# A change to a kernel

A Trainium2 kernel in raw Bass. Each change is traced through the code before it is run; then its result is given, and at the end why.

## The inputs

From the reference program:

~~~python
D_MODEL = 1024
BATCH = 1
SEQ = 128
DEPTH = 2
DEC_BATCH = 1
DEC_SEQ = 128
PAST_LEN = 128
GRID_W = 64
HEAD_DIM = 64
ROPE_THETA = 10000.0
ROPE_FREQS = HEAD_DIM // 4
Q_BLOCK = 128
RMS_EPS = 1e-6
N_EVEN = (DEPTH + 1) // 2
N_ODD = DEPTH // 2
A_Q_HEADS = 8
A_KV_HEADS = 2
A_GROUP = A_Q_HEADS // A_KV_HEADS
B_HEADS = 4
B_V_DIM = 2 * HEAD_DIM
A_Q_W = A_Q_HEADS * HEAD_DIM
A_KV_W = A_KV_HEADS * HEAD_DIM
B_QK_W = B_HEADS * 2 * HEAD_DIM
B_V_W = B_HEADS * B_V_DIM
AB_IN = A_Q_W + 2 * A_KV_W + 2 * B_QK_W + B_V_W
AB_OUT = A_Q_W + B_V_W
AB_SPLITS = (A_Q_W, A_Q_W + A_KV_W, A_Q_W + 2 * A_KV_W, A_Q_W + 2 * A_KV_W + B_QK_W,
             A_Q_W + 2 * A_KV_W + 2 * B_QK_W)
C_HEADS = 16
C_WIDTH = C_HEADS * HEAD_DIM
NA_ROWS = 8
NA_COLS = 16
N_EXPERTS = 16
N_GROUPS = 4
EXPERTS_PER_GROUP = N_EXPERTS // N_GROUPS
TOP_K = 2
D_EXPERT = 1024
kernel_name = 'hybrid_diffusion_prefix_step'
F32 = jnp.float32
~~~

The reference program's inputs, by name, type and shape:

~~~text
x_prompt: float32 [1, 128, 1024]
x_sample: float32 [1, 128, 1024]
cache_a_k: float32 [1, 1, 128, 2, 64]
cache_a_v: float32 [1, 1, 128, 2, 64]
cache_b_k: float32 [1, 1, 128, 4, 2, 64]
cache_b_v: float32 [1, 1, 128, 4, 128]
cache_c_k: float32 [1, 1, 128, 16, 64]
cache_c_v: float32 [1, 1, 128, 16, 64]
c: float32 [1, 1024]
c_ctx: float32 [1024]
w_mod: float32 [2, 1024, 6144]
b_mod: float32 [2, 6144]
norm_mix: float32 [2, 1024]
norm_ffn: float32 [2, 1024]
w_in_ab: float32 [1, 1024, 2304]
w_out_ab: float32 [1, 1024, 1024]
a_q_norm: float32 [1, 64]
a_k_norm: float32 [1, 64]
b_q_norm: float32 [1, 64]
b_k_norm: float32 [1, 64]
lam_q1: float32 [1, 64]
lam_k1: float32 [1, 64]
lam_q2: float32 [1, 64]
lam_k2: float32 [1, 64]
b_subln: float32 [1, 128]
w_in_c: float32 [1, 1024, 3072]
w_out_c: float32 [1, 1024, 1024]
c_q_norm: float32 [1, 64]
c_k_norm: float32 [1, 64]
c_rpb: float32 [1, 16, 15, 31]
w_router: float32 [1024, 16]
b_router: float32 [16]
w_gate: float32 [2, 16, 1024, 1024]
w_up: float32 [2, 16, 1024, 1024]
w_down: float32 [2, 16, 1024, 1024]
~~~

## The kernel

This version passes the check below. Parts that the changes do not touch are left out, as marked.

~~~python
import numpy as np
import concourse.bass as bass
from concourse import mybir
from contextlib import ExitStack
F32 = mybir.dt.float32
I32 = mybir.dt.int32
ALU = mybir.AluOpType
ACT = mybir.ActivationFunctionType
AX = mybir.AxisListType
D = 1024
P = 128
DC = D // P
TT = 2
LAYERS = 2
HD = 64
GRID_W = 64
# ... lines 17 to 21 left out
NE, NG, EG = 16, 4, 4
NA_COLS = 16
LAM_INIT = 0.2
MASKED = -1.0e30
UC = 512
SLOTS = 6
CAP = 64
ROUNDS_MAX = TT * P // CAP
PAIRS = NE // 2
MOE_UNITS = 12
GC = 4 * UC
AHEAD = 4
OUTSIDE = AHEAD + 7
SHIFT = 5
LAST_PIECES = [(6, 0, 2), (6, 2, 4), (8, 0, 2), (8, 2, 4), (10, 0, 2), (10, 2, 3), (10, 3, 4)]
# ... lines 37 to 43 stand in the diff
    _at += _n
NCONST = _at
NFIRST = CONST["upper"][0]
def constants():
    c = np.zeros((P, NCONST), np.float32)
    def block(name):
        at, n = CONST[name]
        return c[:, at:at + n]
    row, lane = np.arange(P)[:, None], np.arange(P)[None, :]
    block("ident")[:] = row == lane
# ... lines 54 to 59 stand in the diff
    block("mhalf")[:] = -0.5
    col = np.arange(P) % GRID_W
    first = np.clip(col - NA_COLS // 2, 0, GRID_W - NA_COLS)
    inside = (col[None, :] >= first[:, None]) & (col[None, :] < first[:, None] + NA_COLS)
    block("neg")[:] = np.where(inside, 0.0, MASKED)
    block("low4")[:] = (np.arange(4)[None, :] < np.arange(4)[:, None]).reshape(1, 16)
    freq = 10000.0 ** (-np.arange(16, dtype=np.float32) / np.float32(16))
    for half, pos in enumerate((np.arange(P) // GRID_W, np.arange(P) % GRID_W)):
        angle = pos.astype(np.float32)[:, None] * freq.astype(np.float32)[None, :]
        for part, sign in ((0, -1.0), (1, 1.0)):
            at = half * 32 + part * 16
            block("cos")[:, at:at + 16] = np.cos(angle)
            block("ssin")[:, at:at + 16] = sign * np.sin(angle)
    block("before")[:] = -1.0 - CAP * np.repeat(np.arange(ROUNDS_MAX), NE)[None, :]
    block("thr")[:] = CAP * np.arange(1, ROUNDS_MAX)[None, :]
# ... lines 75 to 89 left out
FILL = {
    0: {"front": [("in", 0, 1), ("hT", 0, 0), ("in", 1, 1), ("in", 2, 1), ("in", 3, 1)],
# ... lines 92 to 103 left out
        7: [("hT", 1, 1), ("wo", 0, 0), ("rt", 1), ("hk", 1), ("wo", 1, 0), ("rc",), ("xT",), ("mod", 1, 1, 2),
            ("rt", 0), ("hT", 1, 0), ("mod", 1, 1, 3), ("hk", 0), ("pos",), ("nextT", 1)]},
    1: {"front": [("in", 0, 1), ("hT", 0, 0), ("in", 1, 1), ("in", 2, 1), ("in", 3, 1)],
# ... lines 107 to 117 left out
        7: [("hT", 1, 1), ("wo", 0, 0), ("hk", 1), ("wo", 1, 0), ("rt", 1), ("xT",),
            ("rt", 0), ("hT", 1, 0), ("hk", 0), ("pos",)]}}
def banks_of(l, item):
# ... lines 121 to 129 left out
    if kind == "hT":
        return [("hT", l) + rest + (h,) for h in range(2)]
# ... lines 132 to 205 left out
def build(nc, a):
    ctx = ExitStack()
    with ctx:
        def sb(name, shape, dt=F32):
            return ctx.enter_context(nc.sbuf_tensor(name, shape, dt))
        def sem(name):
            return ctx.enter_context(nc.semaphore(name))
# ... lines 213 to 217 left out
        hT = sb("hT", [P, DC, TT * P])
# ... lines 219 to 230 left out
        early = sb("early", [P, UC])
# ... lines 232 to 247 left out
        chosen = sb("chosen", [P, TT, NE])
        gate = sb("gate", [P, TT, NE])
        st2 = sb("st2", [P, 4])
        cnt = sb("cnt", [P, 4])
        cnt8 = sb("cnt8", [P, TT * NG])
        wr0 = cmp[:, 128:256].rearrange("p (c e) -> p c e", c=DC)
        rounds = sb("rounds", [P, 1], I32)
        slot_of = sb("slot_of", [P, TT, NE])
        SLOT_COLS = ROUNDS_MAX * NE + 2
        slot_t = sb("slot_t", [P, TT, SLOT_COLS])
        gate_t = sb("gate_t", [P, TT, SLOT_COLS])
        bank = [ctx.enter_context(nc.psum_tensor(f"bank{i}", [P, 512], F32)) for i in range(8)]
        sums_bank = bank[0]
        def K(name):
            at, n = CONST[name]
            return const[:, at:at + n]
        lamv = early[:, 0:256].rearrange("p (i d) -> p i d", i=4)
        lamw = early[:, 256:384].rearrange("p (i d) -> p i d", i=2)
        subg = early[:, 384:512]
        qkv = [work[:, 3072 * t:3072 * (t + 1)] for t in range(TT)]
# ... lines 268 to 284 left out
        def kept_rows(e, c, j):
# ... lines 286 to 288 left out
            return (gbuf[:, 2 + j, :], gbuf[:, j, :], tmp[:, j, :], (early, m4)[j][:, :])[c]
        y = work[:, 1024:3072].rearrange("p (t d) -> p t d", t=2)
        hT_flat = hT[:, :, :].rearrange("p c n -> p (c n)")
        hgT = hT_flat[:, 0:1024].rearrange("p (c s) -> p c s", c=8)
# ... lines 293 to 299 left out
        def htok(t):
            return work[:, 12288 - D * t:13312 - D * t]
        pick = work[:, 13312:13568].rearrange("p (t s) -> p t s", t=2)
# ... lines 303 to 308 left out
        moe_used = [sem(f"moe_used{l}") for l in range(LAYERS)]
        moe_ld = [[sem(f"moe_loaded{l}_{i}") for i in range(SLOTS)] for l in range(LAYERS)]
        last_ld = [[sem(f"last_loaded{l}_{i}") for i in range(len(LAST_PIECES))] for l in range(LAYERS)]
        ahead_ld = [[sem(f"ahead_loaded{l}_{e}") for e in range(2)] for l in range(LAYERS)]
        ld_first, ld_const, ld_vec, ld_gb, ld_small, ld_router = (
            sem(n) for n in ("ld_first_const", "ld_const", "ld_vec", "ld_gate_bias", "ld_small", "ld_router"))
        ld_x = [sem(f"ld_x{t}") for t in range(TT)]
        ld_cache = [sem(f"ld_cache{l}") for l in range(LAYERS)]
# ... lines 317 to 319 left out
        out_kv = [sem(f"out_kv{l}") for l in range(LAYERS)]
# ... lines 321 to 324 left out
        gate_spread = [sem(f"gate_spread{t}") for t in range(TT)]
        gates_out = sem("gates_out")
        gate_rows = nc.dram_tensor("gate_rows", (LAYERS, TT, D), F32, kind="Internal").ap()
# ... lines 328 to 332 left out
        chunk_ready = {"act": sem("chunk_modulated_act"), "dve": sem("chunk_modulated_dve")}
        power_asked, power_taken = sem("power_asked"), sem("power_taken")
        ssq_ready, xn_ready, x_ready = sem("ssq_ready"), sem("xn_ready"), sem("x_ready")
        copied, squares, normed, bias_masked = sem("qkv_copied"), sem("squares"), sem("qk_normed"), sem("bias_masked")
        max_ready, shared, o_ready = (sem(n) for n in ("max_ready", "probs_shared", "o_ready"))
        prompt_scored = sem("prompt_scored")
        router_scaled = sem("router_scaled")
        logit_max, mask_ready, rounds_ready = (sem(n) for n in ("logit_max", "mask_ready", "rounds_ready"))
# ... lines 341 to 347 stand in the diff
        powers = {}
        for l in range(LAYERS):
            n = SQUARED[l] // HD
            powers["norm", l, 0, 1], powers["norm", l, 0, 0] = ss[:, 1:2], ss[:, 0:1]
            powers["qk", l, 1], powers["qk", l, 0] = hss[:, 32:32 + n], hss[:, 0:n]
            if l == 0:
                powers["sub", 0, 1], powers["sub", 0, 0] = hss[:, 32:36], hss[:, 32:36]
            powers["norm", l, 1, 1], powers["norm", l, 1, 0] = ss[:, 1:2], ss[:, 0:1]
# ... lines 356 to 362 left out
        one, other = ("modT", 0, 0), ("hT", 0, 0, 1, 1)
# ... lines 364 to 377 left out
        mods_used = {u: i + 1 for i, u in enumerate(u for l in range(LAYERS) for u in released(l) if u[0] == "mod")}
        unit_no = {u: i for i, u in enumerate(units)}
        free_order = [[u for u in released(l) if u != APART] for l in range(LAYERS)]
        place, MOE_RING = {}, []
        for l in range(LAYERS):
            first = list(range(SLOTS)) if l == 0 else [MOE_RING[0][(i - OUTSIDE) % SLOTS] for i in range(SLOTS)]
            mine = ring_units(l)
            assert sorted(mine) == sorted(free_order[l])
            for i, u in enumerate(mine):
                place[u] = first[i] if i < SLOTS else place[free_order[l][i - SLOTS]]
# ... lines 388 to 392 left out
        projected = [("qkv", l, u, t) for l in range(LAYERS)
# ... lines 394 to 402 left out
        def used(n, k):
            if isinstance(n, int):
# ... lines 405 to 420 left out
        def last_bank(t, u):
            return bank[2 + 2 * t + u]
        def bank_of(name):
            return bank[1 + (number[name] + SHIFT) % 7]
# ... lines 425 to 438 left out
        block = ctx.enter_context(nc.Block())
        @block.sync
        def _(sp):
# ... lines 442 to 449 left out
            def experts(l):
                m = M[l]
                def load(k, at, to, loaded):
# ... lines 453 to 456 left out
                    sp.dma_start(to, flat_w.rearrange(order, h=2, p=P)[half]).then_inc(loaded, 16)
# ... lines 458 to 469 left out
                def load_quarter(e):
                    src = quarter_of(a["w_gate"], e, 0, "(p h r) -> h p r")
                    sp.dma_start(last_quarter(e), src).then_inc(m["quarters_loaded"], 16)
                def load_halves(n, k, turn_of):
                    w, h, order = (a["w_down"], 1, "(h p r) -> h p r") if k else (a["w_gate"], 0, "(p h r) -> h p r")
                    for half in range(2):
                        for e in range(2):
# ... lines 477 to 479 left out
                            if half == 0:
                                sp.wait_ge(m["rows_used"], turn_of)
# ... lines 482 to 484 left out
                def load_where_kept():
                    sp.wait_ge(M[l]["kept_used"], 1)
                    src = a["w_up"][l].rearrange("e k n -> (e k n)")[2 * D * D:3 * D * D].rearrange("(p h r) -> h p r", h=2, p=P)[1]
                    for c in range(4):
                        for j in range(2):
                            at = D * c + UC * j
                            sp.dma_start(kept_rows(1, c, j), src[:, at:at + UC]).then_inc(M[l]["kept_loaded1"], 16)
# ... lines 492 to 508 left out
                def load_first(k):
                    slot = moe_slot(l, k)
                    sp.wait_ge(*read_at(free_order[l][k - SLOTS]))
                    if l == 1 and k < 2:
# ... lines 513 to 515 left out
                        sp.dma_start(flat[slot][:, 3 * D:4 * D], src).then_inc(m["half_loaded0"], 16)
# ... lines 517 to 552 left out
                sp.wait_ge(filled, fill(("hT", l, 1, 0, 1)))
# ... lines 554 to 619 left out
        def _(pool):
            pool.memset(cond[:, :, :], 0.0).then_inc(cleared, 1)
            pool.memset(gates[:, :, :], 0.0).then_inc(cleared, 1)
            def power(*which):
                v = powers[which]
                pool.wait_ge(power_asked, list(powers).index(which) + 1)
                pool.tensor_tensor(v, v, K("mhalf")[:, 0:v.shape[1]], ALU.pow).then_inc(power_taken, 1)
# ... lines 627 to 698 left out
        def _(pe):
# ... lines 700 to 747 left out
            def norm(l, kind, t):
# ... lines 749 to 756 left out
            def project(l, u, t):
# ... lines 758 to 764 left out
                first = (u, t) == (0, 1)
                for h in range(2):
                    if not first:
                        pe.wait_ge(*emptied_by(("hT", l, 0, t, h)))
                for i in range(DC):
# ... lines 770 to 772 left out
                    elif first:
                        pe.wait_ge(*emptied_by(("hT", l, 0, t, (i + 1) % 2)))
# ... lines 775 to 860 left out
            def logits(l, t):
# ... lines 862 to 865 left out
                for c in range(DC):
                    if c % 4 == 0:
                        pe.wait_ge(*emptied_by(("hT", l, 1, 1, c // 4) if t else ("xT", l, c // 4)))
                    ins = pe.matmul(b[:, 0:NE], hT[:, c, t * P:(t + 1) * P], (wr if t else wr0)[:, c, :], start=c == 0, stop=c == DC - 1)
# ... lines 870 to 872 left out
            def token_rows(l, t):
                for h in range(2):
                    if (l, t, h) == (1, 0, 1):
                        keep_busy(4)
                    pe.wait_ge(*emptied_by(("hT", l, 1, t, h)))
                    transposes(("hk", l, t, h), [hT[:, 4 * h + i, t * P:(t + 1) * P] for i in range(4)])
            def shift_logits(l):
# ... lines 880 to 882 left out
                for c in range(DC):
                    ins = pe.matmul(b[:, 0:NE], modc[:, l, 2, 0, c:c + 1].to_broadcast([P, P]), wr[:, c, :], start=c == 0, stop=c == DC - 1)
# ... lines 885 to 892 left out
            def positions(l):
# ... lines 894 to 898 left out
                pe.matmul(b[:, 0:16], K("upper"), chosen[:, 0, :], start=True, stop=True)
                pe.matmul(b[:, 16:32], K("upper"), chosen[:, 1, :], start=True, stop=False)
                pe.matmul(b[:, 16:32], K("ones"), chosen[:, 0, :], start=False, stop=True).then_inc(filled, 1)
                b = bank_free(("count", l))
                pe.matmul(b[:, 0:16], K("ones"), chosen[:, 0, :], start=True, stop=False)
                pe.matmul(b[:, 0:16], K("ones"), chosen[:, 1, :], start=False, stop=True).then_inc(filled, 1)
            def meanwhile(l, point):
                job = {"in": project, "modT": mod_transposed, "wo": out_project, "rt": logits, "hk": token_rows,
                       "oT": outputs_transposed, "hT": norm, "T": heads_transposed, "pos": positions}
# ... lines 908 to 930 left out
            def experts(l):
                m = M[l]
                def gather(n, halves=(0, 1)):
                    first = isinstance(n, int) and n == 0
                    pe.wait_ge(m["picked"], n + 1)
                    for h in halves:
                        if not first:
                            pe.wait_ge(m["gate_taken"], 2 * n + h - 1)
                        for c in range(4):
                            for t in range(TT):
# ... lines 941 to 946 stand in the diff
                        pe.wait_ge(m[f"yd{h}_ready"], n)
                        for t in (1, 0):
                            pe.matmul(bank[4 + 2 * t + h][:, :], GT[:, t, :], yd[:, h * UC:(h + 1) * UC],
                                      start=True, stop=True).then_inc(m["scattered"], 1)
                def product(n, k, banks, lhs, ready, half_done=None):
                    early = isinstance(n, int)
                    turn_of = [ring_turn(n, k + e) if early else k + e - OUTSIDE for e in range(2)]
                    apart = [early and ((n, k) == (0, SLOTS + 2) or (n, k, e) == (1, SLOTS, 0)) for e in range(2)]
                    slots = [None if o is None else moe_slot(l, o) for o in turn_of]
                    h = k // 2 % 2
                    for e in range(2):
                        if apart[e]:
                            pe.wait_ge(m["kept_loaded1" if n else f"kept_loaded{e}"], 128 * (n + 1))
                        elif slots[e] is None:
                            pe.wait_ge(ahead_ld[l][e], 16 * (n + 1) + (16 if (n, k) == (2, SLOTS + 2) else 0))
                        else:
                            pe.wait_ge(moe_ld[l][slots[e]], (0 if early else 32 * n) + 16 * (1 + turn_of[e] // SLOTS))
                    def weights(e, c, j):
                        if l == 1 and early and (n, k, c) == (0, 0, 3):
                            return last_quarter(e)[:, j * UC:(j + 1) * UC]
# ... lines 967 to 980 stand in the diff
                                ins = pe.matmul(bank[banks[j]][64 * e:64 * e + 64, :], lhs[:, 4 * h + c, 64 * e:64 * e + 64],
                                                weights(e, c, j),
                                                start=(h, c) == (0, 0), stop=(h, c) == (1, 3), tile_position=(0, 64 * e))
                                if (j, c) == (1, 3) and slots[e] is not None:
                                    ins.then_inc(moe_used[l], 1)
                        if early and (n, k, j) == (0, SLOTS + 2, 1):
                            ins.then_inc(m["kept_used"], 1)
                        if early and (n, k, j) in ((0, SLOTS, 1), (1, 4, 1), (2, 0, 1)):
                            ins.then_inc(m["up_done"], 1)
                        if by_halves and (j, c) == (1, 1):
                            ins.then_inc(m["rows_used"], 1)
                        if half_done and (j, c) == (0, 3):
                            ins.then_inc(half_done, 1)
                def last_product(n, k, banks, lhs, half_done):
                    h = k // 2 % 2
                    slots = [moe_slot(l, k + e - OUTSIDE) for e in range(2)]
                    for i, (unit, c0, c1) in enumerate(LAST_PIECES):
                        if unit != k:
                            continue
                        pe.wait_ge(last_ld[l][i], 32)
                        for j in range(2):
                            for c in range(c0, c1):
                                for e in range(2):
                                    ins = pe.matmul(bank[banks[j]][64 * e:64 * e + 64, :], lhs[:, 4 * h + c, 64 * e:64 * e + 64],
# ... lines 1005 to 1010 left out
                def expert_gate_rows(t):
                    pe.wait_ge(gates_taken, 2 * l + 2)
                    for u in range(2):
                        i = 4 + 2 * u + t
                        pe.matmul(bank[4 + 2 * t + u][:, :], K("selg")[:, i:i + 1].to_broadcast([P, P]), gates[:, l, :],
                                  start=True, stop=True).then_inc(m["gates_spread"], 1)
                def last_scatter():
                    for t in (1, 0):
                        for h in range(2):
                            pe.wait_ge(m["yd_gated"], 3 - 2 * t + h)
# ... lines 1021 to 1024 left out
                def hidden_transposed(n, h):
                    pe.wait_ge(m["hid_done"], 2 * n + h + 1)
                    for c in range(4):
                        ins = pe.transpose(bank[4 + h][:, c * P:(c + 1) * P], quarter(hid, h, c), K("ident"))
                    ins.then_inc(m["ht_done"], 1)
                last = number["modT", 1, 1] if l == 0 else number["count", 1]
                before, behind = ([jobs[k][0] for k in range(last - 6, last + 1) if (bank_of(jobs[k][0]) is bank[1]) == first] for first in (True, False))
                pe.wait_ge(*emptied_by(before[0]))
                for t in range(TT):
# ... lines 1034 to 1036 left out
                def gates_transposed(n):
                    pe.wait_ge(m["gates_picked"], n + 1)
                    for t in range(TT):
                        ins = pe.transpose(bank[3][:, t * P:(t + 1) * P], gpick[:, t, :], K("ident"))
                    ins.then_inc(m["gt_done"], 1)
                def pair(n, final=False):
# ... lines 1043 to 1048 left out
                    product(n, 0, (0, 1), hgT, m["hg_ready"])
                    if isinstance(n, int) and n == 0:
# ... lines 1051 to 1057 left out
                    product(n, 2, (0, 1), hgT, m["hg_ready"], m["gate_half"])
                    pe.wait_ge(m["gt_ready"], n + 1)
                    product(n, 4, (2, 3), hgT, m["hg_ready"])
                    if final:
                        last_product(n, 6, (2, 3), hgT, m["up_half"])
                        pe.wait_ge(m["gates_ready"], 4)
                    else:
                        product(n, 6, (2, 3), hgT, m["hg_ready"], m["up_half"])
                    if not (isinstance(n, int) and n == 0):
# ... lines 1067 to 1071 left out
                    if final:
                        pe.wait_ge(m["ht_ready"], 2 * n + 1)
                        last_product(n, 8, (6, 7), hidT, None)
                        pe.wait_ge(m["ht_ready"], 2 * n + 2)
# ... lines 1076 to 1110 left out
        def _(act):
# ... lines 1112 to 1117 left out
            def mod(l, group):
# ... lines 1119 to 1123 left out
                act.activation(m4[:, :], sums_bank[:, :], ACT.Copy).then_inc(mod_emptied, 1)
            def norm(l, kind, t):
# ... lines 1126 to 1149 left out
            def rows_transposed(l):
                name = ("xT", l, 0)
                act.wait_ge(filled, fill(name))
                act.activation(hT[:, 0:4, 0:P], bank_of(name)[:, :].rearrange("p (c q) -> p c q", c=4), ACT.Copy).then_inc(emptied["act"], 1)
            def router(l, t):
                act.wait_ge(logit_max, TT * l + 2 - t)
# ... lines 1156 to 1158 left out
            def token_rows(l, t):
                act.wait_ge(out_kv[l], 64 if l == 0 else 32)
                for h in range(2):
                    name = ("hk", l, t, h)
                    act.wait_ge(filled, fill(name))
                    act.activation(htok(t)[:, h * UC:(h + 1) * UC], bank_of(name)[:, :], ACT.Copy).then_inc(emptied["act"], 1)
            def project(l, u, t):
                name, n, m = ("qkv", l, u, t), unit_cols(("in", l, u)), squared_cols(l, u)
                b = bank_of(name)
                act.wait_ge(filled, fill(name))
                ins = act.activation(qkv[t][:, u * UC:u * UC + n], b[:, 0:n], ACT.Copy)
# ... lines 1170 to 1175 left out
            def heads_transposed(l, t):
                own = P * t
                for i in range(2 + K_JOBS[l, t]):
                    name = ("T", l, t, i)
                    act.wait_ge(filled, fill(name))
                    src = bank_of(name)[:, :].rearrange("p (c q) -> p c q", c=4)
# ... lines 1182 to 1186 left out
                    elif i == 2:
                        for kv in range(2):
                            for half in range(2):
                                ins = act.activation(KT[64 * half:64 * half + 64, kv, 0:own + P],
                                                     bank_of(name)[64 * kv:64 * kv + 64, 0:own + P], ACT.Copy)
                        ins.then_inc(emptied["act"], 1)
                        continue
# ... lines 1194 to 1196 left out
                    act.activation(dst, src, ACT.Copy).then_inc(emptied["act"], 1)
            def exps(l, j):
# ... lines 1199 to 1204 left out
                for e in range(2):
                    for i in range(2):
                        h = 2 * e + i
                        ins = act.activation(PR[:, j % 2, h, 0:nk], bank_of(("S", l, t, b, e))[:, i * nk:(i + 1) * nk], ACT.Exp,
                                             bias=nm[:, j % 2, h:h + 1], scale=SCALE, accum_out=rs[:, j % 2, h:h + 1])
                    ins.then_inc(emptied["act"], 1)
            def probs_transposed(l, j):
# ... lines 1212 to 1214 left out
                for k in range(pt_jobs(l, t, b)):
                    name = ("PT", l, t, b, k)
                    act.wait_ge(filled, fill(name))
                    act.activation(PTs[:, j % 2, k * per:(k + 1) * per, :],
                                   bank_of(name)[:, 0:per * P].rearrange("p (c q) -> p c q", c=per),
                                   ACT.Copy).then_inc(emptied["act"], 1)
            def outputs_transposed(l, t):
                act.wait_ge(filled, fill(("oT", 0, t)))
                act.activation(oT(0, t, 4, 4), bank_of(("oT", 0, t))[:, :], ACT.Copy).then_inc(emptied["act"], 1)
            def meanwhile(l, point):
                for item in FILL[l].get(point, []):
# ... lines 1226 to 1229 left out
                    elif item[0] in ("oT", "hT") or item[0] == "T" and l == 1:
                        {"oT": outputs_transposed, "hT": modulate, "T": heads_transposed}[item[0]](l, *item[1:])
            def attention(l):
# ... lines 1233 to 1238 left out
                for j in range(TURNS):
                    probs_transposed(l, j)
                    if j == 6:
                        norm(l, 1, 1)
                    if (l, j) == (0, 1):
                        heads_transposed(0, 0)
                    if j + 2 < TURNS:
                        exps(l, j + 2)
                    meanwhile(l, (j,))
                    if j + 1 < TURNS:
                        meanwhile(l, j)
            def experts(l):
# ... lines 1251 to 1258 stand in the diff
                    act.wait_ge(m["ht_done"], 2 * n + h + 1)
                    act.activation(hidT[:, 4 * h:4 * h + 4, :], bank[4 + h][:, :].rearrange("p (c s) -> p c s", c=4),
                                   ACT.Copy).then_inc(m["ht_ready"], 1)
                def sigmoid(n, h):
                    if h == 0:
                        act.wait_ge(m["gate_half"], n + 1)
                    else:
                        act.wait_ge(moe_used[l], used(n, 3))
                    act.activation(sg[:, h * UC:(h + 1) * UC], bank[h][:, :], ACT.Sigmoid).then_inc(m["sig_done"], 1)
                def pair(n, final=False):
                    act.wait_ge(m["gt_done"], n + 1)
                    act.activation(GT[:, :, :], bank[3][:, 0:2 * P].rearrange("p (t q) -> p t q", t=2),
                                   ACT.Copy).then_inc(m["gt_ready"], 1)
                    if final:
                        for i, (t, u) in enumerate(((1, 0), (1, 1), (0, 0), (0, 1))):
                            act.wait_ge(m["gates_spread"], i + 1)
                            act.activation(gbuf[:, 2 * t + u, :], bank[4 + 2 * t + u][:, :], ACT.Copy).then_inc(m["gates_ready"], 1)
# ... lines 1276 to 1278 left out
                    if not final:
                        gathered(n + 1)
                    hidden_transposed(n, 1)
                    if not final:
                        act.wait_ge(moe_used[l], used(n, 11))
                        act.activation(yd[:, UC:2 * UC], bank[7][:, :], ACT.Copy).then_inc(m["yd1_ready"], 1)
                gathered(0)
# ... lines 1286 to 1295 left out
            for l in range(LAYERS):
                norm(l, 0, 1)
# ... lines 1298 to 1300 left out
                norm(l, 0, 0)
# ... lines 1302 to 1310 left out
                norm(l, 1, 0)
# ... lines 1312 to 1320 left out
        @block.vector
        def _(dve):
# ... lines 1323 to 1330 left out
            def taken(which):
                dve.wait_ge(power_taken, list(powers).index(which) + 1)
            def mod(l, group):
                name = ("modT", l, group)
                dve.wait_ge(filled, fill(name))
                columns = bank_of(name)[:, :].rearrange("p (c j s) -> p s j c", c=4, j=4)[:, 0:TT, :, :]
                shaped = [v for v in (2 * group, 2 * group + 1) if v not in (2, 5)]
                for v in shaped:
                    v4, j = v - v // 3, 2 * (v % 2)
                    ins = dve.tensor_tensor(modc[:, l, v4, :, :].rearrange("p t (j c) -> p t j c", j=2), columns[:, :, j:j + 2, :],
                                            bT[:, 48 * l + 8 * v:48 * l + 8 * v + 8].rearrange("p (j c) -> p j c", j=2).unsqueeze(1).to_broadcast([P, TT, 2, 4]),
# ... lines 1342 to 1358 left out
                if group == 2:
                    dve.wait_ge(mod_ready, 2 * l + 2)
                    dve.wait_ge(ld_router, 32)
                    dve.tensor_tensor(wr0, wr[:, :, :], modc[:, l, 3, 0, :].unsqueeze(2).to_broadcast([P, DC, NE]), ALU.mult).then_inc(router_scaled, 1)
# ... lines 1363 to 1386 left out
            def prompt_rows(l):
                if l == 0:
                    name = ("rc", 0)
                    dve.wait_ge(filled, fill(name))
                    dve.tensor_copy(rc[:, :], bank_of(name)[:, 0:NE]).then_inc(emptied["dve"], 1)
                name = ("xT", l, 1)
                dve.wait_ge(filled, fill(name))
                dve.tensor_copy(hT[:, 4:8, 0:P], bank_of(name)[:, :].rearrange("p (c q) -> p c q", c=4)).then_inc(emptied["dve"], 1)
            def largest_logit(l, t):
                name = ("rt", l, t)
                dve.wait_ge(filled, fill(name))
                if t == 0:
                    dve.wait_ge(*(emptied_by(("rc", 0)) if l == 0 else (shift_taken, 1)))
                    dve.scalar_tensor_tensor(out=lg[:, :], in0=bank_of(name)[:, 0:NE], scalar=ss[:, 0:1], in1=rc[:, :],
                                             op0=ALU.mult, op1=ALU.add).then_inc(emptied["dve"], 1)
                    dve.wait_ge(*emptied_by(name))
                then(dve.tensor_reduce(st2[:, t:t + 1], bank_of(name)[:, 0:NE] if t else lg[:, :], AX.X, ALU.max))
                dve.tensor_scalar(st2[:, t:t + 1], st2[:, t:t + 1], -1.0, None, ALU.mult).then_inc(logit_max, 1)
            def project(l, u, t):
# ... lines 1406 to 1411 left out
                elif t == 1:
                    dve.wait_ge(filled, fill(name))
                    dve.tensor_copy(qkv[1][:, u * UC:u * UC + n], bank_of(name)[:, 0:n]).then_inc(emptied["dve"], 1)
# ... lines 1415 to 1493 left out
            def outputs(l, j):
# ... lines 1495 to 1499 left out
                dve.tensor_copy(dst, bank_of(name)[:, 0:256]).then_inc(emptied["dve"], 1)
# ... lines 1501 to 1507 left out
            def sub_norm(t):
# ... lines 1509 to 1511 left out
                dve.tensor_tensor(v, v, subg[:, :].unsqueeze(1).to_broadcast([P, 4, 2 * HD]), ALU.mult).then_inc(o_ready, 1)
            def out_project(l, u, t):
# ... lines 1514 to 1516 left out
                dve.tensor_tensor(tmp[:, k % 2, :], bank_of(name)[:, :], gbuf[:, k, :], ALU.mult).then_inc(emptied["dve"], 1)
# ... lines 1518 to 1553 left out
            def beaten(out, values, groups, width):
                v = values.rearrange("p (g i) -> p g i", i=width)
                mine = v.unsqueeze(3).to_broadcast([P, groups, width, width])
                others = v.unsqueeze(2).to_broadcast([P, groups, width, width])
# ... lines 1558 to 1561 left out
                then(dve.tensor_tensor(same, others, mine, ALU.is_equal))
                low = K("low4").rearrange("p (i j) -> p i j", i=4).unsqueeze(1).to_broadcast([P, groups, width, width])
                then(dve.tensor_tensor(same, same, low, ALU.mult))
                then(dve.tensor_reduce(out.rearrange("p (g i) -> p g i", i=width), both, AX.X, ALU.add))
            def router(l):
                flat = lambda v: v[:, :, :].rearrange("p t e -> p (t e)")
                per_token = lambda v: v.unsqueeze(2).to_broadcast([P, TT, NE])
# ... lines 1569 to 1573 left out
                beaten(flat(top), flat(sel), TT * NG, EG)
# ... lines 1575 to 1577 left out
                beaten(cnt8[:, :], gsum[:, :], TT, NG)
                by_group = lambda v: flat(v).rearrange("p (g i) -> p g i", i=EG)
                dve.scalar_tensor_tensor(out=by_group(chosen), in0=cnt8[:, :].unsqueeze(2).to_broadcast([P, TT * NG, EG]), scalar=0.0,
                                         in1=by_group(top), op0=ALU.is_equal, op1=ALU.mult).then_inc(mask_ready, 1)
# ... lines 1582 to 1586 left out
                by_rounds = lambda v: v.unsqueeze(1).to_broadcast([P, ROUNDS_MAX, NE])
# ... lines 1588 to 1590 left out
                for t in range(TT):
# ... lines 1592 to 1594 left out
                b = bank_of(name)
                dve.scalar_tensor_tensor(out=slot_of[:, :, :], in0=b[:, 0:32].rearrange("p (t e) -> p t e", t=TT), scalar=1.0,
                                         in1=chosen[:, :, :], op0=ALU.add, op1=ALU.mult).then_inc(emptied["dve"], 1)
                dve.wait_ge(*emptied_by(name))
            def slots(l):
                name = ("count", l)
                by_rounds = lambda v: v.unsqueeze(1).to_broadcast([P, ROUNDS_MAX, NE])
                table = lambda v, t: v[:, t, 0:ROUNDS_MAX * NE].rearrange("p (r e) -> p r e", e=NE)
                dve.wait_ge(filled, fill(name))
                dve.tensor_reduce(cnt[:, 0:1], bank_of(name)[:, 0:16], AX.X, ALU.max).then_inc(emptied["dve"], 1)
                dve.wait_ge(*emptied_by(name))
                for t in range(TT):
                    ins = dve.tensor_tensor(table(slot_t, t), by_rounds(slot_of[:, t, :]), K("before").rearrange("p (r e) -> p r e", e=NE), ALU.add)
                then(ins)
            def count_rounds(l):
                then(dve.tensor_scalar(cmp[:, 0:ROUNDS_MAX - 1], K("thr"), cnt[:, 0:1], None, ALU.is_lt))
# ... lines 1611 to 1613 left out
            def experts(l):
                m = M[l]
                def one_hots(n):
                    for t in range(TT):
                        for e in range(2):
                            ins = dve.tensor_scalar(pick[:, t, CAP * e:CAP * e + CAP], K("iota"), slot_t[:, t, bass.ds(2 * n + e, 1)], None, ALU.is_equal)
                    ins.then_inc(m["picked"], 1)
                    gated_one_hots(n)
                def gated_one_hots(n):
                    for t in range(TT):
                        for e in range(2):
                            col = bass.ds(2 * n + e, 1)
                            ins = dve.tensor_scalar(gpick[:, t, CAP * e:CAP * e + CAP], K("iota"), slot_t[:, t, col], gate_t[:, t, col],
# ... lines 1627 to 1636 stand in the diff
                    dve.tensor_tensor(hid[:, half], sg[:, half], bank[h][:, :], ALU.mult).then_inc(m["gate_taken"], 1)
                def hidden(n, h):
                    dve.wait_ge(m["gate_taken"], 2 * n + h + 1)
                    half = slice(h * UC, (h + 1) * UC)
                    if h == 0:
                        dve.wait_ge(m["up_half"], n + 1)
                    elif isinstance(n, int) and n == 0:
# ... lines 1644 to 1646 left out
                    dve.tensor_tensor(hid[:, half], hid[:, half], bank[2 + h][:, :], ALU.mult).then_inc(m["hid_done"], 1)
                def add_scattered(n):
                    for h in range(2):
                        for t in (1, 0):
                            dve.wait_ge(m["scattered"], 4 * n + (2 * h + 2 - t))
                            cols = slice(h * UC, (h + 1) * UC)
                            dve.tensor_tensor(y[:, t, cols], y[:, t, cols], bank[4 + 2 * t + h][:, :], ALU.add).then_inc(m["y_added"], 1)
                def add_earlier(n):
                    dve.wait_ge(m["y_added"], 4 * n + 4)
                    dve.wait_ge(m["gates_ready"], 4)
                    for u in range(2):
                        for t in range(TT):
# ... lines 1659 to 1662 left out
                def gate_down(t, u):
                    dve.tensor_tensor(ydg[t][:, u * UC:(u + 1) * UC], bank[6 + u][:, :], gbuf[:, 2 * t + u, :], ALU.mult).then_inc(m["yd_gated"], 1)
# ... lines 1665 to 1668 left out
                def pair(n, final=False):
                    if not (isinstance(n, int) and n == 0):
                        add_scattered(n)
                    dve.wait_ge(m["gt_done"], n + 1)
# ... lines 1673 to 1680 left out
                    dve.wait_ge(m["down_half"], n + 1)
# ... lines 1682 to 1686 left out
                    dve.tensor_copy(yd[:, 0:UC], bank[6][:, :]).then_inc(m["yd0_ready"], 1)
                    if isinstance(n, int) and n == 0:
# ... lines 1689 to 1724 left out
            for name, dst in ((("vecT",), vT), (("bT",), bT)):
                dve.wait_ge(filled, fill(name))
                dve.tensor_copy(dst[:, :].rearrange("p (r c) -> p c r", c=DC),
                                bank_of(name)[:, 0:dst.shape[1]].rearrange("p (c r) -> p c r", c=DC)).then_inc(emptied["dve"], 1)
# ... lines 1729 to 1732 left out
            for l in range(LAYERS):
# ... lines 1734 to 1748 left out
                if l == 0:
                    rotate()
                    dve.wait_ge(lam_exp, 1)
                    then(dve.tensor_tensor(lam[:, 0:1], lam[:, 3:4], lam[:, 2:3], ALU.subtract))
                    then(dve.tensor_scalar(lam[:, 0:1], lam[:, 0:1], -LAM_INIT, None, ALU.add))
                attention(l)
                modulate(l, 1, 1)
                out_project(l, 0, 0)
                if l == 0:
                    largest_logit(l, 1)
                out_project(l, 1, 0)
                prompt_rows(l)
# ... lines 1761 to 1768 stand in the diff
        "c", "c_ctx", "w_mod", "b_mod", "norm_mix", "norm_ffn", "w_in_ab", "w_out_ab", "a_q_norm", "a_k_norm",
        "b_q_norm", "b_k_norm", "lam_q1", "lam_k1", "lam_q2", "lam_k2", "b_subln", "w_in_c", "w_out_c",
        "c_q_norm", "c_k_norm", "c_rpb", "w_router", "b_router", "w_gate", "w_up", "w_down"]
_OUTS = [("y_prompt", (1, 128, 1024)), ("y_sample", (1, 128, 1024)),
         ("new_a_k", (1, 1, 128, 2, 64)), ("new_a_v", (1, 1, 128, 2, 64)),
         ("new_b_k", (1, 1, 128, 4, 2, 64)), ("new_b_v", (1, 1, 128, 4, 128)),
         ("new_c_k", (1, 1, 128, 16, 64)), ("new_c_v", (1, 1, 128, 16, 64))]
def kernel(**inputs):
# ... lines 1777 to 1780 left out
    for name in _INS:
        arr = np.ascontiguousarray(inputs[name])
# ... lines 1783 to 1786 left out
    for name, shape in _OUTS:
        flat = nc.dram_tensor("out_" + name, (P, int(np.prod(shape)) // P), F32, kind="ExternalOutput").ap()
# ... lines 1789 to 1792 left out
~~~

## The check

Each version is built for the chip and then run in the instruction-level simulator with its race detector on. The run must end, and the outputs must be finite and agree with the reference within bounds. A version can fail by a data race, a semaphore race, a deadlock, NaN or inf, wrong values, a read of memory that it has not written, or a refusal by the build. The simulator fills memory that was never written with NaN and refuses most reads of bytes that still belong to an earlier tile.

## Change 1, to the kernel above

~~~diff
--- before.py
+++ after.py
@@ -37,7 +37,7 @@
 CONST = {}
 _at = 0
 for _name, _n in (("ident", P), ("mhalf", HD),
-                  ("upper", P), ("ones", P), ("iota", CAP), ("selg", 8),
+                  ("upper", P), ("ones", P), ("iota", CAP), ("iota1", CAP), ("selg", 8),
                   ("neg", P), ("low4", 16), ("cos", HD), ("ssin", HD), ("thr", ROUNDS_MAX - 1),
                   ("before", ROUNDS_MAX * NE)):
     CONST[_name] = (_at, _n)
@@ -54,6 +54,7 @@
     block("upper")[:] = row < lane
     block("ones")[:] = 1.0
     block("iota")[:] = np.arange(CAP)[None, :]
+    block("iota1")[:] = 1.0 + np.arange(CAP)[None, :]
     for j in range(4):
         for t in range(TT):
             block("selg")[:, 2 * j + t] = (np.arange(P) == 32 * j + t) | (np.arange(P) == 32 * j + 2)
@@ -341,7 +342,8 @@
         dve_step = sem("dve_step")
         M = [{n: sem(f"{n}{l}") for n in (
             "up_done", "picked", "gathered", "hg_ready", "sig_done", "hid_done", "scattered", "y_added",
-            "gates_spread", "gates_ready", "kept_loaded0", "kept_loaded1", "gates_picked", "gt_done", "gt_ready", "ht_done", "ht_ready", "yd0_ready", "yd1_ready", "gate_half", "up_half", "down_half", "gate_taken", "yd_gated", "kept_used", "rows_used", "quarters_loaded", "half_loaded0", "half_loaded1")} for l in range(LAYERS)]
+            "gates_spread", "gates_ready", "kept_loaded0", "kept_loaded1", "gates_picked", "gt_done", "gt_ready", "ht_done", "ht_ready", "yd0_ready", "yd1_ready", "gate_half", "up_half", "down_half", "gate_taken", "yd_gated", "kept_used", "half_gathered", "half_ready")
+            + (("rows_used", "quarters_loaded", "half_loaded0", "half_loaded1") if l == 1 else ())} for l in range(LAYERS)]
         def halved(l, kind, t):
             return (l, kind, t) in HALVED
         HALVED = [(0, 1, 0), (1, 0, 1), (1, 1, 0)]
@@ -941,6 +943,8 @@
                                 at = (4 * h + c) * P
                                 ins = pe.matmul(bank[2 if first and h else h][:, c * P:(c + 1) * P], htok(t)[:, at:at + P], pick[:, t, :],
                                                 start=t == 0, stop=t == 1)
+                            if first and (h, c) == (0, 1):
+                                ins.then_inc(m["half_gathered"], 1)
                         ins.then_inc(m["gathered"], 1)
                 def scatter(n):
                     for h in range(2):
@@ -967,14 +971,17 @@
                         if apart[e]:
                             return kept_rows(1 if n else e, c, j)
                         return (ahead[e] if slots[e] is None else rows4[slots[e]])[:, c, j * UC:(j + 1) * UC]
-                    pe.wait_ge(ready, 2 * n + 1 + h)
                     by_halves = early and l == 1 and (n, k) in ((0, 0), (0, 2))
+                    first = early and (n, k) == (0, 0)
+                    pe.wait_ge(*((m["half_ready"], 1) if first else (ready, 2 * n + 1 + h)))
                     if early and l == 1 and (n, k) in ((0, MOE_UNITS - 2), (1, 0)):
                         pe.wait_ge(m["half_loaded%d" % n], 32 if n else 64)
                     for j, rows in [(j, range(2 * half, 2 * half + 2)) for half in range(2) for j in range(2)] if by_halves else [(j, range(4)) for j in range(2)]:
                         if (k, j) == (0, 1) and not (early and n == 0):
                             pe.wait_ge(ready, 2 * n + 2)
                         for c in rows:
+                            if first and (j, c) == (0, 2):
+                                pe.wait_ge(ready, 1)
                             if l == 1 and early and (n, k, c, j) == (0, 0, 3, 0):
                                 pe.wait_ge(m["quarters_loaded"], 32)
                             for e in range(2):
@@ -1251,8 +1258,14 @@
                 m = M[l]
                 def gathered(n):
                     for h in range(2):
+                        first = isinstance(n, int) and n == 0
+                        if first and h == 0:
+                            act.wait_ge(m["half_gathered"], 1)
+                            act.activation(hgT[:, 0:2, :], bank[0][:, 0:2 * P].rearrange("p (c s) -> p c s", c=2), ACT.Copy).then_inc(m["half_ready"], 1)
+                            act.wait_ge(m["gathered"], 1)
+                            act.activation(hgT[:, 2:4, :], bank[0][:, 2 * P:4 * P].rearrange("p (c s) -> p c s", c=2), ACT.Copy).then_inc(m["hg_ready"], 1)
+                            continue
                         act.wait_ge(m["gathered"], 2 * n + h + 1)
-                        first = isinstance(n, int) and n == 0
                         act.activation(hgT[:, 4 * h:4 * h + 4, :], bank[2 if first and h else h][:, :].rearrange("p (c s) -> p c s", c=4),
                                        ACT.Copy).then_inc(m["hg_ready"], 1)
                 def hidden_transposed(n, h):
@@ -1627,10 +1640,8 @@
                                                     ALU.is_equal, ALU.mult)
                     ins.then_inc(m["gates_picked"], 1)
                 def first_one_hots():
-                    for t in range(TT):
-                        for e in range(2):
-                            ins = dve.tensor_scalar(pick[:, t, CAP * e:CAP * e + CAP], K("iota"), slot_of[:, t, e:e + 1], -1.0, ALU.subtract, ALU.is_equal)
-                    ins.then_inc(m["picked"], 1)
+                    dve.tensor_tensor(pick.rearrange("p t (e s) -> p t e s", e=2), K("iota1").unsqueeze(1).unsqueeze(1).to_broadcast([P, TT, 2, CAP]),
+                                      slot_of[:, :, 0:2].unsqueeze(3).to_broadcast([P, TT, 2, CAP]), ALU.is_equal).then_inc(m["picked"], 1)
                 def gated(n, h):
                     dve.wait_ge(m["sig_done"], 2 * n + h + 1)
                     half = slice(h * UC, (h + 1) * UC)
@@ -1761,8 +1772,9 @@
                 if l == 1:
                     largest_logit(l, 1)
                 norm_asked(l, 1, 0)
+                taken(("norm", l, 1, 0))
+                largest_logit(l, 0)
                 normed_rows(l, 1, 0)
-                largest_logit(l, 0)
                 router(l)
                 experts(l)
 _INS = ["x_prompt", "x_sample", "cache_a_k", "cache_a_v", "cache_b_k", "cache_b_v", "cache_c_k", "cache_c_v",
~~~

### Trace

1. The hunks, in the diff's order.
   - `CONST` gains `iota1`, 64 fp32 columns, after `iota`. `constants()` fills it with 1..64.
   - `M`: `half_gathered` and `half_ready` are added for both layers. `rows_used`, `quarters_loaded`, `half_loaded0` and `half_loaded1` now exist for layer 1 only.
   - PE `gather`: for the first pair, the last matmul of (h, c) = (0, 1) increments `half_gathered`.
   - PE `product`: at (n, k) = (0, 0) the opening wait becomes `half_ready` >= 1, and `ready` >= 1 moves to (j, c) = (0, 2).
   - ACT `gathered`: for the first pair the h = 0 copy of `bank[0]` into `hgT[:, 0:4]` is split in two.
   - DVE `first_one_hots`: four `tensor_scalar` become one `tensor_tensor` writing `pick`.
   - DVE main loop: `largest_logit(l, 0)` moves ahead of `normed_rows(l, 1, 0)`, behind a new `taken`.

2. Constants. `iota1` adds 64 x 4 = 256 bytes per partition, so growth is small. `NFIRST = CONST["upper"][0]` stays 128 + 64 = 192, because the new block lies after `upper`. `NCONST` follows `_at`. The load of the columns beyond `NFIRST` is in lines left out; `iota` next to the new block is used the same way by `one_hots`.

3. Semaphores. Could layer 0 look up a removed key? In `product`, `rows_used` is incremented only under `by_halves`, which carries `l == 1`. The waits on `half_loaded%d` and `quarters_loaded` also carry `l == 1`, and so does the sync increment under `if l == 1 and k < 2`. The calls of `load_quarter` and `load_halves` are not printed. The count is unchanged: layer 0 loses 4 and gains 2, layer 1 gains 2. No fault shows here.

4. One-hots. The old form gave (iota - slot_of) == -1, which is iota + 1 == slot_of. The new form compares `iota1`, 1..64, with `slot_of` directly, giving the same truth value for small integers. Shapes: `pick` [P, 2, 128] becomes [P, 2, 2, 64]; `iota1` broadcasts to [P, 2, 2, 64]; `slot_of[:, :, 0:2]` with `unsqueeze(3)` broadcasts to the same. All operands are in SBUF over 128 partitions from partition 0. The producer of `slot_of` increments `emptied["dve"]`, and `dve.wait_ge(*emptied_by(name))` follows it before use. `picked` still rises by one. This closes.

5. `largest_logit(l, 0)` moved. It reads `ss[:, 0:1]` in layer 0; `taken(("norm", l, 1, 0))` puts the pow result before that read. It waits for the fill of `("rt", l, 0)`. In the printed `FILL`, `("rt", 0)` precedes `("hT", 1, 0)`, so that fill does not come after the rows that `normed_rows` presumably supplies. Layer 0's `rc` was released earlier by `prompt_rows`. The body of `normed_rows` is left out, so nothing stronger can be said, but no cycle appears in the printed lines.

6. The gather, first pair. PE runs h = 0, c = 0..3, t = 0..1, into `bank[2 if first and h else h]`, which is `bank[0]` for h = 0. c = 0 writes columns 0:128, c = 1 writes 128:256, then `half_gathered` becomes 1. c = 2 and c = 3 write 256:384 and 384:512 of the same bank, with `gathered` becoming 1 on the last. h = 1 goes to `bank[2]`.
   Meanwhile ACT does `act.wait_ge(m["half_gathered"], 1)` and reads `bank[0][:, 0:2 * P]`. Does anything hold c = 2 back until that read ends? The printed loop has no wait between c = 1 and c = 2; the only waits are `picked` and, for later pairs, `gate_taken`. So PE can write columns 256:512 of `bank[0]` while ACT reads columns 0:256 of it, on all 128 partitions. The Trainium skill's PSUM page says that a TensorE write and a ScalarE read of one bank and quadrant collide even at disjoint columns, raising `PSUM_COLLISION`, with no arbitration. That is a conflict that nothing orders.

7. The product at (0, 0). Its call is `product(n, 0, (0, 1), hgT, m["hg_ready"])`, so j = 0 outputs to `bank[0]`. Previously `ready` >= 1 meant that ACT had emptied all of `bank[0]`. Now the first matmul needs only `half_ready` >= 1, which rises when chunks 0 and 1 are copied.
   The first matmul writes `bank[0][0:64, :]`, 512 columns wide, with `start=True`; e = 1 writes `bank[0][64:128, :]`. The ACT copy of `bank[0][:, 2 * P:4 * P]` still has to wait for `gathered` >= 1 and then run. Does the later `pe.wait_ge(ready, 1)` guard it? That wait stands at (j, c) = (0, 2), after the c = 0 and c = 1 matmuls have already overwritten columns 256:512.
   With `by_halves` in layer 1 the order is (0,0), (0,1), (1,0), (1,1), then (0,2): again the wait follows the writes. PE is in program order, so the product does come after the gather's own writes, but that says nothing about ACT's read. The read and the overwrite touch the same bytes in both layers.

8. Could another wait cover step 7? The slot waits (`moe_ld`) concern weights only. Lines 1043 to 1048 are left out and stand before this product; an `hg_ready` wait there would make `half_ready` pointless, and it still would not touch step 6, which lies inside `gather`. The `hgT` side itself is sound: chunks 0 and 1 are read after `half_ready`, chunks 2 and 3 after `hg_ready` >= 1. The later count is kept too: `hg_ready` is 1 after the second half and 2 after h = 1.

9. Weighing. The constants, semaphore keys, one-hots and moved logit step show no fault. The split copy fails twice on `bank[0]`: first PE chunks 2 and 3 against ACT's read of chunks 0 and 1, then the product's overwrite against ACT's read of chunks 2 and 3. The first is met in layer 0's first gather. Wrong values could follow from the second, but the race detector should report an unordered access pair or bank conflict sooner. The forecast is a data race.

Verdict before the run: it fails with a data race (chance of passing: 4 in 100).

### Result

The version failed with a data race.

~~~text
PsumBankConflict: PSUM bank conflict (core 0): Activation READ(bank0) and the earlier PE WRITE(bank0) both use PSUM bank 0, partitions 0-31, and nothing orders them: the earlier instruction is PE instruction #538 and engine Activation is only synchronized with PE instructions through #534.
Prior Instruction I-1916 :  PE Matmult out=[dt.float32@bank0_set+384:[[512, 128], [1, 128]]] in=[dt.float32@work_set+13440:[[15360, 128], [1, 128]], dt.float32@work_set+11648:[[15360, 128], [1, 128]]] start_tensor_calc=False stop_tensor_calc=True tile_size=(128, 128) tile_position=(0, 0)  update:S[gathered0]++1
Current Instruction I-4464 : ACT Activation wait:S[half_gathered0]>=1 out=[dt.float32@hT_set:[[2048, 128], [1, 256]]] in=[dt.float32@bank0_set:[[512, 128], [1, 256]], 0, 1, 0] func=ActivationFunctionType.Copy  update:S[half_ready0]++1
~~~

## Trying a fix

Step 6 found it: PE #538 writes `bank0` columns 384:512, while ACT's `half_gathered0` wait covers PE only through #534. Step 7 adds the early product overwrite. Chunks 2 and 3 need another bank, and layer 1's `by_halves` product must not enter it before `hg_ready`.

~~~diff
--- before.py
+++ after.py
@@ -942,5 +942,5 @@
                             for t in range(TT):
                                 at = (4 * h + c) * P
-                                ins = pe.matmul(bank[2 if first and h else h][:, c * P:(c + 1) * P], htok(t)[:, at:at + P], pick[:, t, :],
+                                ins = pe.matmul(bank[(2 * h or c // 2) if first else h][:, c * P:(c + 1) * P], htok(t)[:, at:at + P], pick[:, t, :],
                                                 start=t == 0, stop=t == 1)
                             if first and (h, c) == (0, 1):
@@ -981,5 +981,5 @@
                             pe.wait_ge(ready, 2 * n + 2)
                         for c in rows:
-                            if first and (j, c) == (0, 2):
+                            if first and (j, c) in ((0, 2), (1, 0)):
                                 pe.wait_ge(ready, 1)
                             if l == 1 and early and (n, k, c, j) == (0, 0, 3, 0):
@@ -1264,5 +1264,5 @@
                             act.activation(hgT[:, 0:2, :], bank[0][:, 0:2 * P].rearrange("p (c s) -> p c s", c=2), ACT.Copy).then_inc(m["half_ready"], 1)
                             act.wait_ge(m["gathered"], 1)
-                            act.activation(hgT[:, 2:4, :], bank[0][:, 2 * P:4 * P].rearrange("p (c s) -> p c s", c=2), ACT.Copy).then_inc(m["hg_ready"], 1)
+                            act.activation(hgT[:, 2:4, :], bank[1][:, 2 * P:4 * P].rearrange("p (c s) -> p c s", c=2), ACT.Copy).then_inc(m["hg_ready"], 1)
                             continue
                         act.wait_ge(m["gathered"], 2 * n + h + 1)
~~~

Chunks 0 and 1 stay alone in `bank[0]` until `half_ready`; chunks 2 and 3 use `bank[1]`, which the product enters only after `hg_ready` >= 1, in either loop order. `bank[1]` is released by the printed `emptied_by(before[0])` wait, likely ahead of the first gather. Semaphore counts stay the same. The risks are an unprinted PE use of `bank[1]` between gather and product, or a hidden fault in the moved logit step; both look small. Chance of passing: 83 in 100.

The patched version passed the check.

The run reports no conflict; the patched version was not run on a chip. The matmuls of chunks 2 and 3 and ACT's read of them are not ordered within `bank[0]` but moved to `bank[1]`, so ACT's early read of `bank[0]` meets no PE write there. It cures the fault. "Chunks 2 and 3 need another bank" is too strong: a wait on `half_ready` before c = 2, with the product held for `hg_ready`, would also order them. That `bank[1]` is free before the gather rested on left-out lines; the pass settles it for the check. Given up: layer 1's early (1, 0) and (1, 1) rows.

## Why change 1 failed

By the Trainium skill's PSUM page, a TensorE write and a ScalarE read of one bank and quadrant collide even at disjoint columns. Before the change, ACT's wait on `gathered` put its read after all eight of that half's matmuls, and the product waited for the whole copy.

A chip can meet the fault too if the two accesses overlap in time: that page reports error 1004 and mostly wrong data for colliding reads. This kernel on a chip: not run.

The trace in hindsight. The forecast was right, and step 6 decided it. Step 5 is too narrow: with t = 0 `largest_logit` reads `ss[:, 0:1]` in both layers, not only in layer 0, and the new `taken` covers both.

Step 7's second fault was not reported, since the run stopped earlier; the printed code supports it, but no run showed it. The patched version does not have it.

Steps 2, 3 and 5 rested partly on left-out lines: the constant load, the calls of `load_halves` and `load_quarter`, and `normed_rows`. The patched version keeps those hunks and passes, which settles these doubts for the check. Step 8 also leaned on unprinted lines, without effect.

To carry over. When a semaphore is added so that a PSUM evacuation starts partway through a bank's matmuls, check whether TensorE still writes the same quadrants of that bank with nothing that orders those writes after the read, since disjoint columns of one bank and quadrant still collide. Then check that the next group into each bank used waits for every part of the split read from that bank.
